# A change to a kernel

A Trainium2 kernel in Tile. Each change is traced through the code before it is run; then its result is given, and at the end why.

## The inputs

From the reference program:

~~~python
D_MODEL = 1024
BATCH = 1
SEQ = 512
DEPTH = 2
N_MIXERS = 3
POOL_WINDOWS = (2, 4, 8, 16)
POOL_GROUPS = len(POOL_WINDOWS)
POOL_GROUP_DIM = D_MODEL // POOL_GROUPS
SGU_CHUNK = 128
SGU_WIDTH = D_MODEL
SGU_HEAD_DIM = 128
SGU_HEADS = SGU_WIDTH // SGU_HEAD_DIM
MLA_HEADS = 16
MLA_Q_LORA = 256
MLA_KV_LORA = 128
MLA_NOPE = 128
MLA_ROPE = 64
MLA_V = 128
ROPE_THETA = 10000.0
Q_BLOCK = 128
D_FF = 4 * D_MODEL
RMS_EPS = 1e-6
LN_EPS = 1e-5
MAX_POS_OFFSET = 4096
N_POOL_LAYERS = len(range(0, DEPTH, N_MIXERS))
N_SGU_LAYERS = len(range(1, DEPTH, N_MIXERS))
N_MLA_LAYERS = len(range(2, DEPTH, N_MIXERS))
DEPTH_2 = 1
HEAD_DIM = 64
D_ATTN = D_MODEL // 2
D_RWKV = D_MODEL - D_ATTN
N_Q_HEADS = D_ATTN // HEAD_DIM
N_KV_HEADS = max(1, N_Q_HEADS // 4)
Q_PER_KV = N_Q_HEADS // N_KV_HEADS
D_KV = N_KV_HEADS * HEAD_DIM
WINDOW = 128
BLOCK = 128
N_BUCKETS = 32
MAX_DISTANCE = 128
N_RWKV_HEADS = D_RWKV // HEAD_DIM
LORA_DECAY = 64
LORA_ICLR = 64
LORA_GATE = 128
def setup_inputs(seed=0):
    out = dict(first_inputs(seed))
    for name, value in second_inputs(seed + 1).items():
        if name != "x":
            out[name + "_2"] = value
    return out
def setup_inputs(seed=0):
    import zlib
    import numpy as np
    out = dict(_drawn_inputs(seed))
    spreads = {}
    factors = {'sgu_ln_g': 2.818,
     'sgu_ln_b': 8.0,
     'norm_mix_post_2': 3.461,
     'norm_ffn_pre_2': 3.413,
     'norm_ffn_post_2': 4.987,
     'sinks_2': 8.0,
     'ln_x_g_2': 4.145,
     'ln_x_b_2': 4.465,
     'conv_b_2': 3.446}
    for name, (base, spread) in spreads.items():
        noise = np.random.default_rng([zlib.crc32(name.encode()), seed]).standard_normal(out[name].shape)
        drawn = base * np.exp(spread * noise) if base else spread * noise
        out[name] = __import__('jax').numpy.asarray(drawn.astype(out[name].dtype))
    for name, factor in factors.items():
        out[name] = (out[name] * factor).astype(out[name].dtype)
    return out
~~~

## The kernel

This version passes the check below. Parts that the changes do not touch are left out, as marked.

~~~python
import math
from contextlib import ExitStack
import concourse.bass as bass
import concourse.tile as tile
from concourse import mybir
F32 = mybir.dt.float32
R32 = mybir.dt.float32r
AF = mybir.ActivationFunctionType
ALU = mybir.AluOpType
AX = mybir.AxisListType
P = 128
T = 512
D = 1024
KD = D // P
class Net:
    def __init__(self, tc, ctx, a):
        self.tc, self.nc, self.ctx, self.a = tc, tc.nc, ctx, a
        self.n = 0
        pool = lambda name, bufs=1, **kw: ctx.enter_context(tc.tile_pool(name=name, bufs=bufs, **kw))
        self.cst = pool("cst")
        self.xp = pool("xp")
        self.wp = pool("wp", 3)
        self.ps = pool("ps", 6, space=bass.MemoryType.PSUM)
        self.pool = pool
    def name(self, s):
        self.n += 1
        return f"{s}_{self.n}"
    def psum(self, tag="mm", bufs=6):
        return self.ps.tile([P, T], F32, tag=tag, bufs=bufs, name=self.name("ps"))
    def xs(self, nm):
        return self.xp.tile([P, T], F32, tag="x", bufs=8, name=self.name(nm))
    def split(self, src, hi, lo):
        self.nc.scalar.activation(hi, src, AF.Copy)
        self.nc.vector.tensor_tensor(out=lo, in0=src, in1=hi.bitcast(F32), op=ALU.subtract)
    def load_w(self, src, a, b):
        nc = self.nc
        raw = self.wp.tile([P, a, b], F32, tag="raw", bufs=2, name=self.name("raw"))
        nc.sync.dma_start(out=raw, in_=src)
        hi = self.wp.tile([P, a, b], R32, tag="whi", name=self.name("whi"))
        lo = self.wp.tile([P, a, b], R32, tag="wlo", name=self.name("wlo"))
        self.split(raw, hi, lo)
        return hi, lo
    def mm3(self, out, w, x, start, stop):
        mm = self.nc.tensor.matmul
        mm(out, w[0], x[0], start=start, stop=False)
        mm(out, w[0], x[1], start=False, stop=False)
        mm(out, w[1], x[0], start=False, stop=stop)
    def act_pair(self, pool, tag, n=T):
        hi = pool.tile([P, n], R32, tag=tag, name=self.name(tag + "h"))
        lo = pool.tile([P, n], R32, tag=tag, name=self.name(tag + "l"))
        return hi, lo
    def scr(self, n=T, tag="s"):
        return self.sp.tile([P, n], F32, tag=tag, name=self.name(tag))
    def setup(self):
        nc, a, cst = self.nc, self.a, self.cst
        self.cn = cst.tile([P, CN_EARLY], F32, name="cn")
        nc.scalar.dma_start(out=self.cn, in_=a["consts"][:, 0:CN_EARLY])
        c0, c1 = CN["ident"]
        self.ident = self.cn[:, c0:c1]
        c0, c1 = CN["ones"]
        self.ones = self.cn[:, c0:c1]
        c0, c1 = CN["poolfix"]
        self.poolfix = self.cn[:, c0:c1]
        self.eps6 = cst.tile([P, 1], F32, name="eps6")
        nc.vector.memset(self.eps6, 1e-6)
        self.eps5 = cst.tile([P, 1], F32, name="eps5")
        nc.vector.memset(self.eps5, 1e-5)
    def load_params(self, rows, key, eng):
        nc = self.nc
        n = sum(ap.shape[0] for _, ap in rows)
        raw = self.sp.tile([P, P], F32, tag="prm", bufs=1, name=f"prm_{key}")
        cols = self.cst.tile([P, n], F32, name=f"pc_{key}")
        at = 0
        where = {}
        for nm, ap in rows:
            eng.dma_start(out=raw[at : at + ap.shape[0], :], in_=ap)
            where[nm] = (at, ap.shape[0])
            at += ap.shape[0]
        ps = self.psum("sm", 2)
        nc.tensor.transpose(ps[:, :n], raw[:n, :], self.ident[:n, :n])
        nc.vector.tensor_copy(cols, ps[:, :n])
        for nm, (o, k) in where.items():
            self.pc[nm] = cols[:, o : o + k]
    def colsum(self, ps, src, r0, r1):
        for b in range(r0 // P, r1 // P):
            self.nc.tensor.matmul(
                ps[:, b : b + 1], src[:, b * P - r0 : (b + 1) * P - r0], self.ones[:, 0:1], start=True, stop=True
            )
    def rstd_from(self, ps_ap, eps, scale, n):
        nc = self.nc
        sd = self.sp.tile([P, n], F32, tag="t", bufs=8, name=self.name("sd"))
        nc.scalar.activation(sd, ps_ap, AF.Sqrt, bias=eps, scale=scale)
        rs = self.sp.tile([P, n], F32, tag="t", bufs=8, name=self.name("rs"))
        nc.vector.reciprocal(rs, sd)
        return rs
    def bcast(self, rs, nb):
        nc = self.nc
        ps = self.psum("sm", 2)
        for b in range(nb):
            dg = self.sp.tile([P, P], F32, tag="dg", bufs=4, name=self.name("dg"))
            nc.vector.tensor_scalar(dg, self.ident, rs[:, b : b + 1], None, op0=ALU.mult)
            nc.tensor.matmul(ps[:, b * P : (b + 1) * P], self.ones, dg, start=True, stop=True)
        return ps
    def sqsum(self, tiles, r0, r1, scale_cols=None):
        nc = self.nc
        acc = self.scr(r1 - r0)
        for k, xk in enumerate(tiles):
            dst = acc if k == 0 else self.scr(r1 - r0)
            if scale_cols is None:
                nc.scalar.activation(dst, xk[:, r0:r1], AF.Square)
            else:
                nc.scalar.activation(dst, xk[:, r0:r1], AF.Square, scale=scale_cols[:, k : k + 1])
            if k:
                nc.vector.tensor_tensor(out=acc, in0=acc, in1=dst, op=ALU.add)
        return acc
    def rms_bcast(self, tiles, r0=0, r1=T):
        nb = (r1 - r0) // P
        acc = self.sqsum(tiles, r0, r1)
        st = self.psum("sm", 2)
        for b in range(nb):
            self.nc.tensor.matmul(st[:, b : b + 1], acc[:, b * P : (b + 1) * P], self.ones[:, 0:1], start=True, stop=True)
        rs = self.rstd_from(st[:, 0:nb], self.eps6, 1.0 / D, nb)
        return self.bcast(rs, nb)
    def ada_unit(self, i, chunk, u):
        nc = self.nc
        col = chunk * D + u * 256
        raw = self.wp.tile([P, KD, 256], F32, tag="raw", bufs=2, name=self.name("ada"))
        nc.sync.dma_start(out=raw, in_=self.a["ada_w"][i, :, col : col + 256].rearrange("(k p) m -> p k m", p=P))
        acc = self.sp.tile([P, 256], F32, tag="adaacc", bufs=2, name=self.name("adaacc"))
        nc.vector.tensor_scalar(acc, raw[:, 0, :], self.cact[:, 0:1], None, op0=ALU.mult)
        for k in range(1, KD):
            nc.vector.scalar_tensor_tensor(acc, raw[:, k, :], self.cact[:, k : k + 1], acc, op0=ALU.mult, op1=ALU.add)
        ps = self.psum("sm", 2)
        for j in range(2):
            nc.tensor.matmul(ps[:, j : j + 1], acc[:, j * P : (j + 1) * P], self.ones[:, 0:1], start=True, stop=True)
        c = chunk * 8 + u * 2
# ... lines 137 to 139 left out
    def ada_chunk(self, i, chunk):
        for u in range(4):
            self.ada_unit(i, chunk, u)
    def mod_chunk(self, i, chunk):
        return self.mod[i][:, chunk * 8 : chunk * 8 + 8]
    def mod_scale(self, i, chunk, g, nm):
        t = self.cst.tile([P, 8], F32, name=f"{nm}{i}")
        self.nc.vector.scalar_tensor_tensor(t, self.mod_chunk(i, chunk), 1.0, g, op0=ALU.add, op1=ALU.mult)
        return t
# ... lines 149 to 193 left out
    def down(self, pend, put):
        w2, hid = pend
        for m in range(KD):
            ps = self.psum()
            s = slice(m * P, (m + 1) * P)
            n = len(hid)
            for kk in range(n):
                w = w2[kk // 2]
                self.mm3(ps, (w[0][:, kk % 2, s], w[1][:, kk % 2, s]), hid[kk], kk == 0, kk == n - 1)
            put(m, ps)
    def load_x(self):
# ... lines 205 to 208 left out
        for b in range(4):
            raw = self.wp.tile([P, D], F32, tag="raw", bufs=2, name=self.name("xraw"))
# ... lines 211 to 219 left out
    def pool_mixer(self, hp, h32, gs):
        nc, a = self.nc, self.a
        pooled = []
        for gi, win in enumerate((2, 4, 8, 16)):
            for j in range(2):
                src = h32[gi * 2 + j]
                cur, s = src, 1
                while s < win:
                    nxt = self.pad.tile([P, 16 + T], F32, tag="pad2", bufs=3, name=self.name("win"))
# ... lines 229 to 239 left out
    def load_sgu_spatial(self):
        nc, a = self.nc, self.a
        raw = self.wp.tile([P, KD, P], F32, tag="raw", bufs=2, name="wsraw")
        nc.sync.dma_start(out=raw, in_=a["sgu_w_s"][0].rearrange("h t s -> t h s"))
        nc.gpsimd.affine_select(
            out=raw, in_=raw, pattern=[[0, KD], [-1, P]], compare_op=ALU.is_ge, fill=0.0, base=0, channel_multiplier=1)
        t32 = self.wp.tile([P, KD, P], F32, tag="raw", bufs=2, name="wst32")
        for q in range(2):
            ps = self.psum("sm", 2)
            for j in range(4):
                nc.tensor.transpose(ps[:, j * P : (j + 1) * P], raw[:, q * 4 + j, :], self.ident)
            nc.scalar.copy(t32[:, q * 4 : q * 4 + 4, :], ps)
        hi = self.wsp.tile([P, KD, P], R32, name="wshi")
        lo = self.wsp.tile([P, KD, P], R32, name="wslo")
        self.split(t32, hi, lo)
        self.ws = (hi, lo)
        self.lng = self.wsp.tile([P, D], F32, name="lng")
        self.lnb = self.wsp.tile([P, D], F32, name="lnb")
        self.bsb = self.wsp.tile([P, D], F32, name="bsb")
# ... lines 259 to 261 left out
    def sgu(self, h, g1):
# ... lines 263 to 265 left out
        st = [self.sp.tile([P, 2, 6], F32, tag="bst", bufs=4, name=f"bst{n}") for n in range(4)]
        mv = self.sp.tile([P, 4, 2], F32, tag="bmv", bufs=1, name="bmv")
        for j in range(2):
# ... lines 269 to 279 left out
            for n in range(4):
                v = self.hid.tile([P, T], F32, tag="hid", name=self.name("v32"))
# ... lines 282 to 287 left out
        nm = self.sp.tile([P, 4], F32, tag="t", bufs=8, name="nm")
# ... lines 289 to 300 left out
        for u in range(4):
            w = self.load_w(w_in[:, u * 256 : (u + 1) * 256].rearrange("(k p) m -> p k m", p=P), KD, 256)
            for m in range(2):
# ... lines 304 to 307 left out
                t = self.hid.tile([P, T], F32, tag="hid", name=self.name("u32"))
# ... lines 309 to 328 left out
    def proj_add(self, w_ap, act, put):
        for u in range(4):
            w = self.load_w(w_ap[:, u * 256 : (u + 1) * 256].rearrange("(k p) m -> p k m", p=P), KD, 256)
            for m in range(2):
                ps = self.psum()
                for k in range(KD):
                    s = slice(m * P, (m + 1) * P)
                    self.mm3(ps, (w[0][:, k, s], w[1][:, k, s]), act[k], k == 0, k == KD - 1)
                put(u * 2 + m, ps)
    def block2_norms(self, hp):
        nc = self.nc
        gf, gp = self.pc["final_g"], self.pc["norm_mix_pre"]
        a1 = self.sqsum(self.x, 0, T)
        a2 = self.sqsum(self.x, 0, T, gf)
        st = self.psum("sm", 2)
        for j, acc in enumerate((a1, a2)):
            for b in range(4):
                nc.tensor.matmul(
                    st[:, j * 4 + b : j * 4 + b + 1], acc[:, b * P : (b + 1) * P], self.ones[:, 0:1], start=True, stop=True)
        t = lambda nm: self.sp.tile([P, 4], F32, tag="t", bufs=8, name=self.name(nm))
        r1 = self.rstd_from(st[:, 0:4], self.eps6, 1.0 / D, 4)
# ... lines 350 to 364 left out
    def rms_plain(self, hp, tiles, g):
        nc = self.nc
        rb = self.rms_bcast(tiles)
        hs = []
        for k in range(KD):
            h32 = self.scr()
            nc.vector.scalar_tensor_tensor(h32, tiles[k], g[:, k : k + 1], rb, op0=ALU.mult, op1=ALU.mult)
            hk = self.act_pair(hp, "h")
            self.split(h32, *hk)
            hs.append(hk)
        return hs
    def post_norm_add(self, tiles, g):
        nc = self.nc
        rb = self.rms_bcast(tiles)
        for k in range(KD):
            t = self.scr()
            nc.vector.scalar_tensor_tensor(t, tiles[k], g[:, k : k + 1], rb, op0=ALU.mult, op1=ALU.mult)
            nc.vector.tensor_tensor(out=self.x[k], in0=self.x[k], in1=t, op=ALU.add)
    def g(self, nm, shape=None):
        return self.mp.tile(shape or [P, T], F32, tag="g", bufs=G_BUFS, name=self.name(nm))
    def ftile(self, src):
        return src
    def mixer_consts(self, c1):
        nc, a = self.nc, self.a
        self.mc = {}
        for nm in ("mask4", "lvl", "hsel", "bd64", "hselT"):
            c0, c1_ = CN[nm]
            t = self.mcp.tile([P, c1_ - c0], F32, name="c_" + nm)
            nc.scalar.dma_start(out=t, in_=a["consts"][:, c0:c1_])
            self.mc[nm] = t
        self.lw = self.g("lw")
        nc.scalar.dma_start(out=self.lw[0:64, :], in_=a["w_decay_up_2"][0])
        nc.scalar.dma_start(out=self.lw[64:128, :], in_=a["w_iclr_up_2"][0])
        self.wg = self.mcp.tile([P, T], F32, name="wg")
        nc.scalar.dma_start(out=self.wg, in_=a["w_gate_up_2"][0])
        self.om = self.mcp.tile([P, 14], F32, name="om")
        nc.vector.tensor_scalar(self.om, self.pc["rwkv_shift_mix"], -1.0, 1.0, op0=ALU.mult, op1=ALU.add)
        self.oka = self.mcp.tile([P, 4], F32, name="oka")
        nc.vector.tensor_scalar(self.oka, self.pc["k_a"], -1.0, 1.0, op0=ALU.mult, op1=ALU.add)
        self.sinkb = self.mcp.tile([P, 8], F32, name="sinkb")
        nc.scalar.dma_start(out=self.sinkb, in_=a["sinks_2"][0].partition_broadcast(P))
        rb = self.scr(8)
        nc.scalar.dma_start(out=rb[0:32, :], in_=a["rel_bias_2"])
        oh = self.scr(384)
        c0, c1_ = CN["onehot"]
        nc.scalar.dma_start(out=oh[0:32, :], in_=a["consts"][0:32, c0:c1_])
        mr = self.scr(384)
        c0, c1_ = CN["winmask"]
        nc.scalar.dma_start(out=mr[0:8, :], in_=a["consts"][0:8, c0:c1_])
        ps = self.psum("sm", 2)
        nc.tensor.matmul(ps[0:8, 0:384], rb[0:32, 0:8], oh[0:32, 0:384], start=True, stop=True)
        f = self.scr(384)
        nc.vector.tensor_tensor(out=f[0:8, :], in0=ps[0:8, 0:384], in1=mr[0:8, :], op=ALU.add)
        self.fd = self.dp.tile([8, P, 384], F32, name="fd")
        nc.sync.dma_start(out=self.fd, in_=f[0:8, :].unsqueeze(1).to_broadcast([8, P, 384]))
    def proj_tile(self, w, m, h):
        ps = self.psum()
        s = slice(m * P, (m + 1) * P)
        for k in range(KD):
            self.mm3(ps, (w[0][:, k, s], w[1][:, k, s]), h[k], k == 0, k == KD - 1)
        return ps
    def mixer_proj(self, h):
        nc, a = self.nc, self.a
        self.pt = {}
        for u in (9, 5, 6, 3, 4, 7, 8, 2, 0, 1):
            w = self.load_w(a["w_in_2"][0, :, u * 256 : (u + 1) * 256].rearrange("(k p) m -> p k m", p=P), KD, 256)
            for m in range(2):
                c = u * 2 + m
                ps = self.proj_tile(w, m, h)
                t = self.xs(f"p{c}_") if c < 4 else self.g(f"p{c}_")
                if c < 6:
                    nc.scalar.copy(t, ps)
                else:
                    nc.scalar.activation(t, ps, AF.Copy, scale=self.om[:, c - 6 : c - 5])
                    nc.vector.scalar_tensor_tensor(
                        t[:, 1:T], ps[:, 0 : T - 1], self.pc["rwkv_shift_mix"][:, c - 6 : c - 5], t[:, 1:T],
                        op0=ALU.mult, op1=ALU.add)
                self.pt[c] = t
            if u == 9:
                t = self.pt[18]
                nc.scalar.activation(t[0:64, :], t[0:64, :], AF.Tanh)
                nc.scalar.activation(self.pt[19], self.pt[19], AF.Sigmoid)
            if u == 6:
                self.rwkv_keys()
                self.inv_tiles()
            if u in (3, 4):
                for j in (0, 1) if u == 3 else (2, 3):
                    self.rwkv_prep(j)
            if u == 4:
                self.small_inverses()
            if u in (7, 8):
                for j in (0, 1) if u == 7 else (2, 3):
                    v = self.pt[14 + j]
                    nc.sync.dma_start(out=self.cd[4, j], in_=v)
                    nc.vector.tensor_tensor(out=self.bonus[j], in0=self.bonus[j], in1=v, op=ALU.mult)
            if u == 2:
                self.attn_kv()
    def inv_tiles(self):
        t = self.wp.tile([P, 2, 32, 32], F32, tag="whi", bufs=3, name="nt")
        self.nt, self.tinv = t[:, 0], t[:, 1]
    def rwkv_keys(self):
        nc = self.nc
        ps = self.psum("sm", 2)
        for j in range(4):
            sq = self.scr()
            nc.scalar.activation(sq, self.pt[10 + j], AF.Square, scale=self.pc["k_k"][:, j : j + 1])
            nc.tensor.matmul(ps[0:8, :], self.mc["hsel"][:, j * 8 : j * 8 + 8], sq, start=j == 0, stop=j == 3)
        self.kn = self.g("kn")
        nc.scalar.activation(self.kn[0:8, :], ps[0:8, :], AF.Sqrt)
        nc.vector.tensor_scalar(self.kn[0:8, :], self.kn[0:8, :], 1e-12, None, op0=ALU.max)
        nc.vector.reciprocal(self.kn[0:8, :], self.kn[0:8, :])
        self.rst = self.g("rst")
        nc.gpsimd.memset(self.rst, 1.0)
        nc.gpsimd.memset(self.rst.rearrange("p (c t) -> p c t", t=CH)[:, :, 0:1], 0.0)
    def rwkv_prep(self, j):
# ... lines 480 to 491 left out
        L = self.scr()
# ... lines 493 to 510 left out
        at = ea
# ... lines 512 to 547 left out
    def small_inverses(self):
        nc = self.nc
        N, B = self.nt, 32
        Tv = self.tinv
        prod = self.wp.tile([P, B * B], F32, tag="wlo", bufs=3, name="prod")
# ... lines 553 to 565 left out
    def attn_kv(self):
# ... lines 567 to 569 left out
        for kv in range(2):
            t = self.mcp.tile([P, 2, T], F32, name=f"kz{kv}")
# ... lines 572 to 575 left out
        ps = self.psum()
# ... lines 577 to 580 left out
    def attention(self, hq):
        nc = self.nc
        bias = self.g("bias")
        for e in range(2):
            src = self.fd[2 * hq + e]
            src = bass.AP(src.tensor, src.offset + 127, [[383, P], [1, 256]])
            nc.sync.dma_start(out=bias[:, e * 256 : e * 256 + 256], in_=src)
        kv = hq // 2
        q, kz = self.pt[hq], self.kz[kv]
        ops = self.psum()
        for n in range(4):
            lo = P if n == 0 else 0
            b3 = lambda t: t.rearrange("p (e k) -> p e k", e=2)[:, :, lo:256]
            ps = self.psum()
            nc.tensor.matmul(
                b3(ps), q[:, n * P : (n + 1) * P], kz[:, :, (n - 1) * P + lo : (n + 1) * P], start=True, stop=True)
            sc = self.scr()
            nc.vector.scalar_tensor_tensor(b3(sc), b3(ps), 0.125, b3(bias), op0=ALU.mult, op1=ALU.add)
            t2 = lambda nm: self.sp.tile([P, 2], F32, tag="t", bufs=8, name=self.name(nm))
            nm, sk, sm = t2("nm"), t2("sk"), t2("sm")
            nc.vector.tensor_reduce(out=nm, in_=b3(sc), axis=AX.X, op=ALU.max)
            sinks = self.sinkb[:, 2 * hq : 2 * hq + 2]
            nc.vector.tensor_tensor(out=nm, in0=nm, in1=sinks, op=ALU.max)
            nc.vector.tensor_scalar(nm, nm, -1.0, None, op0=ALU.mult)
            nc.vector.tensor_tensor(out=sk, in0=sinks, in1=nm, op=ALU.add)
# ... lines 606 to 612 left out
            for e in range(2):
                nc.vector.tensor_scalar(
                    sc[:, e * 256 + lo : e * 256 + 256], sc[:, e * 256 + lo : e * 256 + 256], sm[:, e : e + 1], None,
                    op0=ALU.mult)
            tps = self.psum()
            for e in range(2):
                for b in range(lo // P, 2):
                    s = slice(e * 256 + b * P, e * 256 + (b + 1) * P)
                    nc.tensor.transpose(tps[:, s], sc[:, s], self.ident)
            pT = self.scr()
            nc.scalar.copy(b3(pT), b3(tps))
            for e in range(2):
                for b in range(lo // P, 2):
                    m = n - 1 + b
                    nc.tensor.matmul(
                        ops[e * 64 : e * 64 + 64, n * P : (n + 1) * P],
                        self.vt[:, m * P + kv * 64 : m * P + kv * 64 + 64],
                        pT[:, e * 256 + b * P : e * 256 + (b + 1) * P], start=b == lo // P, stop=b == 1)
        o32 = self.scr()
        nc.scalar.copy(o32, ops)
        pr = self.act_pair(self.mp, "g")
        self.split(o32, *pr)
        self.mixin[hq] = pr
    def rwkv_local(self, c):
        nc = self.nc
        bd = self.wp.tile([P, 4, 4, P], F32, tag="whi", bufs=3, name=self.name("bd"))
        bv = self.g("bv", [P, 4, P])
        nc.gpsimd.memset(bd, 0.0)
        nc.gpsimd.memset(bv, 0.0)
        for e in range(2):
            p = slice(e * 64, e * 64 + 64)
            for kind in range(4):
                nc.sync.dma_start(
                    out=bd[p, :, kind, e * 64 : e * 64 + 64],
                    in_=self.cd[kind, :, p, c * CH : (c + 1) * CH].rearrange("j p t -> p j t"))
            nc.sync.dma_start(
                out=bv[p, :, e * 64 : e * 64 + 64], in_=self.cd[4, :, p, c * CH : (c + 1) * CH].rearrange("j p t -> p j t"))
        tm = self.wp.tile([P, 3, 4, P], F32, tag="raw", bufs=2, name=self.name("tm"))
        for i in range(3):
            ps = self.psum()
            for j in range(4):
                nc.tensor.transpose(ps[:, j * P : (j + 1) * P], bv[:, j, :] if i == 2 else bd[:, j, 2 + i, :], self.ident)
            nc.scalar.copy(tm[:, i], ps.rearrange("p (j m) -> p j m", j=4))
        A = self.wp.tile([P, 4, 4, P], F32, tag="wlo", bufs=3, name=self.name("A"))
        for j in range(4):
            ps = self.psum()
            for i in range(2):
                nc.tensor.matmul(ps[:, i * 256 : i * 256 + 256], bd[:, j, 2 + i, :], bd[:, j, 0:2, :], start=True, stop=True)
            nc.vector.tensor_tensor(out=A[:, j], in0=ps, in1=self.mc["mask4"], op=ALU.mult)
        p3 = lambda t: t.rearrange("p (j m) -> p j m", j=4)
        hs = lambda nm: self.hp.tile([P, 4, P], F32, tag="h", name=self.name(nm))
        T32 = hs("T")
        for e in range(2):
            td = self.td[e]
            nc.sync.dma_start(
                out=T32[e * 64 : e * 64 + 64], in_=bass.AP(td.tensor, td.offset + c * TD_CHUNK, [[T, 64], [1, T]]))
        ps = self.psum()
        for j in range(4):
            nc.tensor.transpose(ps[:, j * P : (j + 1) * P], T32[:, j, :], self.ident)
        U32 = hs("U")
        nc.scalar.copy(U32, p3(ps))
        ps = self.psum()
        for j in range(4):
            nc.tensor.matmul(ps[:, j * P : (j + 1) * P], A[:, j, 0, :], T32[:, j, :], start=True, stop=True)
        X = hs("X")
        nc.vector.tensor_tensor(out=X, in0=p3(ps), in1=self.mc["lvl"].unsqueeze(1).to_broadcast([P, 4, P]), op=ALU.mult)
        ps = self.psum()
        for j in range(4):
            nc.tensor.matmul(ps[:, j * P : (j + 1) * P], X[:, j, :], U32[:, j, :], start=True, stop=True)
        U = hs("U")
        nc.vector.tensor_tensor(out=U, in0=U32, in1=p3(ps), op=ALU.add)
        return bd, tm, A, U
    def rwkv_chain(self, c, loc, Z, gr):
        nc = self.nc
        bd, tm, A, U = loc
        js = (2 * gr, 2 * gr + 1)
        p3 = lambda t: t.rearrange("p (j m) -> p j m", j=2)
        at = lambda ps, j: ps[:, (j % 2) * P : (j % 2 + 1) * P]
        hs = lambda nm: self.hp.tile([P, 2, 2, P], F32, tag="h", name=self.name(nm))
        ps = self.psum()
        for j in js:
            if Z is not None:
                nc.tensor.matmul(at(ps, j), bd[:, j, 0, :], Z[:, j % 2, :], start=True, stop=False)
            nc.tensor.matmul(at(ps, j), A[:, j, 2, :], tm[:, 2, j, :], start=Z is None, stop=True)
        r1ub = hs("r1ub")
        r1, ub = r1ub[:, 0], r1ub[:, 1]
        nc.scalar.copy(r1, p3(ps[:, 0:256]))
        ps = self.psum()
        for j in js:
            nc.tensor.matmul(at(ps, j), U[:, j, :], r1[:, j % 2, :], start=True, stop=True)
        nc.scalar.copy(ub, p3(ps[:, 0:256]))
        Zn = None
        if c < NCH - 1:
            ps = self.psum()
            for j in js:
                nc.tensor.matmul(at(ps, j), tm[:, 0, j, :], ub[:, j % 2, :], start=True, stop=False)
                nc.tensor.matmul(at(ps, j), tm[:, 1, j, :], tm[:, 2, j, :], start=False, stop=True)
            Zt = hs("Z")
            Zn, zf = Zt[:, 0], Zt[:, 1]
# ... lines 712 to 715 left out
            else:
                for j in js:
                    nc.gpsimd.tensor_scalar(zf[:, j % 2, :], Z[:, j % 2, :], fc(j), None, op0=ALU.mult)
                for j in js:
                    nc.vector.scalar_tensor_tensor(
                        Zn[:, j % 2, :], at(ps, j), fc(j), zf[:, j % 2, :], op0=ALU.mult, op1=ALU.add)
        ps = self.psum()
        for j in js:
            if Z is not None:
                nc.tensor.matmul(at(ps, j), Z[:, j % 2, :], bd[:, j, 1, :], start=True, stop=False)
            nc.tensor.matmul(at(ps, j), ub[:, j % 2, :], A[:, j, 1, :], start=Z is None, stop=False)
            nc.tensor.matmul(at(ps, j), tm[:, 2, j, :], A[:, j, 3, :], start=False, stop=True)
# ... lines 728 to 732 left out
    def rwkv_norm(self, t0, t1):
        nc, pc = self.nc, self.pc
        n = t1 - t0
        vps = self.psum("sm", 2)
        ocs = []
        for j in range(4):
            ps = self.psum()
            o = self.ot[:, j, t0:t1]
            nc.tensor.matmul(ps[:, 0:n], self.mc["bd64"], o, start=True, stop=True)
            nc.vector.scalar_tensor_tensor(o, ps[:, 0:n], -1.0 / 64, o, op0=ALU.mult, op1=ALU.add)
            sq = self.scr(n)
            nc.scalar.activation(sq, o, AF.Square)
            nc.tensor.matmul(vps[0:8, 0:n], self.mc["hsel"][:, j * 8 : j * 8 + 8], sq, start=j == 0, stop=j == 3)
        sd = self.scr(n)
        nc.scalar.activation(sd[0:8, :], vps[0:8, 0:n], AF.Sqrt, bias=self.epsg[0:8, :], scale=1.0 / 64)
        nc.vector.reciprocal(sd[0:8, :], sd[0:8, :])
        for j in range(4):
            cs = slice(j * P, (j + 1) * P)
            o = self.ot[:, j, t0:t1]
            rps = self.psum()
            nc.tensor.matmul(rps[:, 0:n], self.mc["hselT"][0:8, cs], sd[0:8, :], start=True, stop=True)
            y = self.scr(n)
            nc.vector.scalar_tensor_tensor(y, o, pc["ln_x_g"][:, j : j + 1], rps[:, 0:n], op0=ALU.mult, op1=ALU.mult)
            nc.vector.scalar_tensor_tensor(
                y, y, pc["ln_x_b"][:, j : j + 1], self.bonus[j][:, t0:t1], op0=ALU.add, op1=ALU.add)
            gps = self.psum()
            nc.tensor.matmul(gps[:, 0:n], self.wg[:, cs], self.pt[19][:, t0:t1], start=True, stop=True)
            nc.vector.tensor_tensor(out=y, in0=y, in1=gps[:, 0:n], op=ALU.mult)
            if t0 == 0:
                self.mixin[4 + j] = self.act_pair(self.mp, "g")
            m = self.mixin[4 + j]
            self.split(y, m[0][:, t0:t1], m[1][:, t0:t1])
    def mixer(self, h, c1):
        nc = self.nc
        self.mixer_consts(c1)
        self.cd = self.dp.tile([5, 4, P, T], F32, name="cd")
        self.f_mid = self.mcp.tile([P, 4, NCH], F32, name="f_mid")
        self.f_car = self.mcp.tile([P, 4, NCH], F32, name="f_car")
        self.epsg = self.mcp.tile([P, 1], F32, name="epsg")
        nc.vector.memset(self.epsg, 64e-5)
        self.bonus = [None] * 4
        self.ad = self.dp.tile([8, 4 * AD_BLOCK], F32, name="ad")
        self.ot = self.mcp.tile([P, 4, T], F32, name="ot")
        self.mixer_proj(h)
        self.mixin = [None] * 8
        Z = [None, None]
        loc = {0: self.rwkv_local(0), 1: self.rwkv_local(1)}
        for c in range(NCH):
            for gr in range(2):
                Z[gr] = self.rwkv_chain(c, loc[c], Z[gr], gr)
            if c in (3, 7):
                self.rwkv_norm((c - 3) * CH, (c + 1) * CH)
            if c + 2 < NCH:
                loc[c + 2] = self.rwkv_local(c + 2)
            if c < 4:
                self.attention(c)
    def ffn2(self, h):
# ... lines 790 to 792 left out
        f = [self.hid.tile([P, T], F32, tag="f", bufs=8, name=f"f{m}") for m in range(KD)]
        def conv(ps, c):
            t = self.scr()
            nc.scalar.activation(t, ps, AF.Identity, scale=cw(2, c), bias=cb[:, c : c + 1])
            for s in (1, 2):
                nc.vector.scalar_tensor_tensor(t[:, s:], ps[:, 0 : T - s], cw(2 - s, c), t[:, s:], op0=ALU.mult, op1=ALU.add)
            return t
# ... lines 800 to 823 left out
                def put(m, ps, first=g == 1):
                    if first:
                        nc.scalar.copy(f[m], ps)
                    else:
                        nc.vector.tensor_tensor(out=f[m], in0=ps, in1=f[m], op=ALU.add)
# ... lines 829 to 832 left out
    def store(self, out):
        nc = self.nc
        for b in range(4):
            for q in range(2):
                ps = self.psum()
                for j in range(4):
                    nc.tensor.transpose(ps[:, j * P : (j + 1) * P], self.x[q * 4 + j][:, b * P : (b + 1) * P], self.ident)
                t = self.scr()
                (nc.scalar.copy if q else nc.vector.tensor_copy)(t, ps)
                nc.sync.dma_start(out=out[0, b * P : (b + 1) * P, q * T : (q + 1) * T], in_=t)
CN = {}
CN_EARLY = 0
G_BUFS = 22
CH = 64
NCH = T // CH
MID = CH // 2 - 1
AD_BLOCK = P * P + P
TD_CHUNK = CH * T + 64
DECAY = math.exp(-0.5)
def make_consts():
    import numpy as np
    parts, at = [], 0
    def put(name, arr):
        nonlocal at
        full = np.zeros((P, arr.shape[1]), np.float32)
        full[: arr.shape[0]] = arr
        CN[name] = (at, at + arr.shape[1])
        at += arr.shape[1]
        parts.append(full)
# ... lines 862 to 867 left out
    put("poolfix", np.tile(fix.reshape(1, 64), (P, 1)))
    global CN_EARLY
    CN_EARLY = at
# ... lines 871 to 888 left out
    put("winmask", np.tile(np.where(inside, 0.0, -1e30)[None, :], (8, 1)))
    return np.concatenate(parts, axis=1).astype(np.float32)
CONSTS = make_consts()
def build(tc, out, stop=99, **a):
    with ExitStack() as ctx:
        n = Net(tc, ctx, a)
        nc = n.nc
        n.sp = n.pool("sp", 8)
        n.hp = n.pool("hp", 16)
        n.pc = {}
        n.setup()
        rows = [
            ("c", a["c"].rearrange("o (r p) -> (o r) p", p=P)),
            ("norm_mix_g", a["norm_mix_g"].rearrange("i (r p) -> (i r) p", p=P)),
# ... lines 903 to 908 left out
        n.cact = n.cst.tile([P, 8], F32, name="cact")
        nc.scalar.activation(n.cact, n.pc["c"], AF.Silu)
        n.mod = [n.cst.tile([P, 48], F32, name=f"mod{i}") for i in range(2)]
# ... lines 912 to 916 left out
        with tc.tile_pool(name="pad", bufs=8) as pad:
            n.pad = pad
            h32 = []
            for k in range(KD):
                xn = n.scr()
                nc.vector.tensor_tensor(out=xn, in0=rb, in1=n.x[k], op=ALU.mult)
                t = pad.tile([P, 16 + T], F32, tag="pad", name=f"hp{k}")
# ... lines 924 to 929 left out
        gs = n.cst.tile([P, 8], F32, name="gs")
# ... lines 931 to 945 left out
        n.td_all = dp0.tile([2, NCH * TD_CHUNK], F32, name="td")
# ... lines 947 to 952 left out
        def dump():
            for k in range(KD):
                nc.sync.dma_start(out=out[k * P : (k + 1) * P, :], in_=n.x[k])
# ... lines 956 to 966 left out
        with ExitStack() as c1:
            n.hid = c1.enter_context(tc.tile_pool(name="hid", bufs=24))
            with tc.tile_pool(name="wsp", bufs=1) as n.wsp:
                units = [(ch, u) for ch in (1, 0, 2, 4, 3, 5) for u in range(4)]
                def extra(g):
                    if g == 0:
                        n.load_sgu_spatial()
                    for ch, u in units[g * 3 : g * 3 + 3]:
                        n.ada_unit(1, ch, u)
# ... lines 976 to 993 left out
        with ExitStack() as c1:
            n.mcp = c1.enter_context(tc.tile_pool(name="mcp", bufs=1))
            n.mp = c1.enter_context(tc.tile_pool(name="mp", bufs=G_BUFS))
            n.dp = c1.enter_context(tc.tile_pool(name="dp", bufs=1, space=bass.MemoryType.DRAM))
            n.xd = n.dp.tile([KD, P, T], F32, name="xd")
            for k in range(KD):
                nc.sync.dma_start(out=n.xd[k], in_=n.x[k])
            n.td = n.td_all
            n.mixer(h, c1)
            if stop in ("attn", "rw"):
                for k in range(4):
                    hi, lo = n.mixin[k + (4 if stop == "rw" else 0)]
                    t = n.scr()
                    nc.vector.tensor_tensor(out=t, in0=hi.bitcast(F32), in1=lo.bitcast(F32), op=ALU.add)
# ... lines 1008 to 1012 left out
            mix = [n.hp.tile([P, T], F32, tag="h", name=f"mix{m}") for m in range(KD)]
# ... lines 1014 to 1016 left out
                return dump()
        with ExitStack() as c1:
            n.hid = c1.enter_context(tc.tile_pool(name="hid2", bufs=16))
            rows = a["conv_w_2"][0].rearrange("j (r p) -> (j r) p", p=P)
            n.load_params([("conv_w0", rows[0:128])], "c", nc.scalar)
            n.load_params([("conv_w1", rows[128:192]), ("conv_b", a["conv_b_2"].rearrange("i (r p) -> (i r) p", p=P))], "d", nc.scalar)
            def cw(j, c):
                i = j * 64 + c
                return (n.pc["conv_w0"] if i < 128 else n.pc["conv_w1"])[:, i % 128 : i % 128 + 1]
# ... lines 1026 to 1030 left out
_INS = [
# ... lines 1032 to 1037 left out
def kernel(**inputs):
# ... lines 1039 to 1043 left out
    for name in _INS + ["consts"]:
        v = CONSTS if name == "consts" else np.ascontiguousarray(inputs[name])
        arrays[f"in_{name}_dram"] = v
        args[name] = nc.dram_tensor(f"in_{name}_dram", v.shape, mybir.dt.from_np(v.dtype), kind="ExternalInput").ap()
    out = nc.dram_tensor("out_0_dram", (1, T, D), F32, kind="ExternalOutput").ap()
# ... lines 1049 to 1053 left out
~~~

## The check

Each version is built for the chip and then run in the instruction-level simulator with its race detector on. The run must end, and the outputs must be finite and agree with the reference within bounds. A version can fail by a data race, a semaphore race, a deadlock, NaN or inf, wrong values, a read of memory that it has not written, or a refusal by the build. The simulator fills memory that was never written with NaN and refuses most reads of bytes that still belong to an earlier tile. Tile gives a tile its slot at its first write; tiles of one tag take their slots in the order in which the code first writes them, while other ready work may be reordered; a deadlock over slots is found when the kernel is built. The race detector takes semaphore waits and drains, with what follows from them, as order. Queue order serves between TensorE's matmuls and transposes, except in the row-tile case below; on another engine it does not order a compute instruction's write after an earlier compute instruction's read, whatever the distance. It also counts as data races, when nothing orders them, two engines on one PSUM bank and 32-partition quadrant, reads included; two matmuls from different row tiles of one tiling mode into one bank and quadrant; and two Pool instructions in which different Q7 cores both read or both write the same 16 partitions, the cores being counted from each operand's start partition. A wait on an engine's compute instruction covers its earlier compute instructions. Most reads of SBUF or PSUM bytes last written under another tensor's name are refused, padding included.

## Change 1, to the kernel above

~~~diff
--- before.py
+++ after.py
@@ -20,12 +20,15 @@
         self.cst = pool("cst")
         self.xp = pool("xp")
         self.wp = pool("wp", 3)
-        self.ps = pool("ps", 6, space=bass.MemoryType.PSUM)
         self.pool = pool
     def name(self, s):
         self.n += 1
         return f"{s}_{self.n}"
-    def psum(self, tag="mm", bufs=6):
+    def psum_pool(self, **tags):
+        self.tags = tags
+        return self.tc.tile_pool(name=self.name("ps"), bufs=1, space=bass.MemoryType.PSUM)
+    def psum(self, tag="mm", bufs=None):
+        bufs = self.tags[tag]
         return self.ps.tile([P, T], F32, tag=tag, bufs=bufs, name=self.name("ps"))
     def xs(self, nm):
         return self.xp.tile([P, T], F32, tag="x", bufs=8, name=self.name(nm))
@@ -76,7 +79,7 @@
             eng.dma_start(out=raw[at : at + ap.shape[0], :], in_=ap)
             where[nm] = (at, ap.shape[0])
             at += ap.shape[0]
-        ps = self.psum("sm", 2)
+        ps = self.psum("sm")
         nc.tensor.transpose(ps[:, :n], raw[:n, :], self.ident[:n, :n])
         nc.vector.tensor_copy(cols, ps[:, :n])
         for nm, (o, k) in where.items():
@@ -95,7 +98,7 @@
         return rs
     def bcast(self, rs, nb):
         nc = self.nc
-        ps = self.psum("sm", 2)
+        ps = self.psum("sm")
         for b in range(nb):
             dg = self.sp.tile([P, P], F32, tag="dg", bufs=4, name=self.name("dg"))
             nc.vector.tensor_scalar(dg, self.ident, rs[:, b : b + 1], None, op0=ALU.mult)
@@ -116,7 +119,7 @@
     def rms_bcast(self, tiles, r0=0, r1=T):
         nb = (r1 - r0) // P
         acc = self.sqsum(tiles, r0, r1)
-        st = self.psum("sm", 2)
+        st = self.psum("sm")
         for b in range(nb):
             self.nc.tensor.matmul(st[:, b : b + 1], acc[:, b * P : (b + 1) * P], self.ones[:, 0:1], start=True, stop=True)
         rs = self.rstd_from(st[:, 0:nb], self.eps6, 1.0 / D, nb)
@@ -130,7 +133,7 @@
         nc.vector.tensor_scalar(acc, raw[:, 0, :], self.cact[:, 0:1], None, op0=ALU.mult)
         for k in range(1, KD):
             nc.vector.scalar_tensor_tensor(acc, raw[:, k, :], self.cact[:, k : k + 1], acc, op0=ALU.mult, op1=ALU.add)
-        ps = self.psum("sm", 2)
+        ps = self.psum("sm")
         for j in range(2):
             nc.tensor.matmul(ps[:, j : j + 1], acc[:, j * P : (j + 1) * P], self.ones[:, 0:1], start=True, stop=True)
         c = chunk * 8 + u * 2
@@ -245,7 +248,7 @@
             out=raw, in_=raw, pattern=[[0, KD], [-1, P]], compare_op=ALU.is_ge, fill=0.0, base=0, channel_multiplier=1)
         t32 = self.wp.tile([P, KD, P], F32, tag="raw", bufs=2, name="wst32")
         for q in range(2):
-            ps = self.psum("sm", 2)
+            ps = self.psum("sm")
             for j in range(4):
                 nc.tensor.transpose(ps[:, j * P : (j + 1) * P], raw[:, q * 4 + j, :], self.ident)
             nc.scalar.copy(t32[:, q * 4 : q * 4 + 4, :], ps)
@@ -340,7 +343,7 @@
         gf, gp = self.pc["final_g"], self.pc["norm_mix_pre"]
         a1 = self.sqsum(self.x, 0, T)
         a2 = self.sqsum(self.x, 0, T, gf)
-        st = self.psum("sm", 2)
+        st = self.psum("sm")
         for j, acc in enumerate((a1, a2)):
             for b in range(4):
                 nc.tensor.matmul(
@@ -380,6 +383,8 @@
             t = self.scr()
             nc.vector.scalar_tensor_tensor(t, tiles[k], g[:, k : k + 1], rb, op0=ALU.mult, op1=ALU.mult)
             nc.vector.tensor_tensor(out=self.x[k], in0=self.x[k], in1=t, op=ALU.add)
+    def as_(self):
+        return self.sp.tile([P, T], F32, tag="s", bufs=8, name=self.name("as"))
     def g(self, nm, shape=None):
         return self.mp.tile(shape or [P, T], F32, tag="g", bufs=G_BUFS, name=self.name(nm))
     def ftile(self, src):
@@ -411,7 +416,7 @@
         mr = self.scr(384)
         c0, c1_ = CN["winmask"]
         nc.scalar.dma_start(out=mr[0:8, :], in_=a["consts"][0:8, c0:c1_])
-        ps = self.psum("sm", 2)
+        ps = self.psum("sm")
         nc.tensor.matmul(ps[0:8, 0:384], rb[0:32, 0:8], oh[0:32, 0:384], start=True, stop=True)
         f = self.scr(384)
         nc.vector.tensor_tensor(out=f[0:8, :], in0=ps[0:8, 0:384], in1=mr[0:8, :], op=ALU.add)
@@ -464,7 +469,7 @@
         self.nt, self.tinv = t[:, 0], t[:, 1]
     def rwkv_keys(self):
         nc = self.nc
-        ps = self.psum("sm", 2)
+        ps = self.psum("sm")
         for j in range(4):
             sq = self.scr()
             nc.scalar.activation(sq, self.pt[10 + j], AF.Square, scale=self.pc["k_k"][:, j : j + 1])
@@ -587,16 +592,16 @@
             nc.sync.dma_start(out=bias[:, e * 256 : e * 256 + 256], in_=src)
         kv = hq // 2
         q, kz = self.pt[hq], self.kz[kv]
-        ops = self.psum()
+        ops = self.psum("at")
         for n in range(4):
             lo = P if n == 0 else 0
             b3 = lambda t: t.rearrange("p (e k) -> p e k", e=2)[:, :, lo:256]
-            ps = self.psum()
+            ps = self.psum("at")
             nc.tensor.matmul(
                 b3(ps), q[:, n * P : (n + 1) * P], kz[:, :, (n - 1) * P + lo : (n + 1) * P], start=True, stop=True)
-            sc = self.scr()
+            sc = self.as_()
             nc.vector.scalar_tensor_tensor(b3(sc), b3(ps), 0.125, b3(bias), op0=ALU.mult, op1=ALU.add)
-            t2 = lambda nm: self.sp.tile([P, 2], F32, tag="t", bufs=8, name=self.name(nm))
+            t2 = lambda nm: self.sp.tile([P, 2], F32, tag="ta", bufs=9, name=self.name(nm))
             nm, sk, sm = t2("nm"), t2("sk"), t2("sm")
             nc.vector.tensor_reduce(out=nm, in_=b3(sc), axis=AX.X, op=ALU.max)
             sinks = self.sinkb[:, 2 * hq : 2 * hq + 2]
@@ -614,12 +619,12 @@
                 nc.vector.tensor_scalar(
                     sc[:, e * 256 + lo : e * 256 + 256], sc[:, e * 256 + lo : e * 256 + 256], sm[:, e : e + 1], None,
                     op0=ALU.mult)
-            tps = self.psum()
+            tps = self.psum("at")
             for e in range(2):
                 for b in range(lo // P, 2):
                     s = slice(e * 256 + b * P, e * 256 + (b + 1) * P)
                     nc.tensor.transpose(tps[:, s], sc[:, s], self.ident)
-            pT = self.scr()
+            pT = self.as_()
             nc.scalar.copy(b3(pT), b3(tps))
             for e in range(2):
                 for b in range(lo // P, 2):
@@ -628,7 +633,7 @@
                         ops[e * 64 : e * 64 + 64, n * P : (n + 1) * P],
                         self.vt[:, m * P + kv * 64 : m * P + kv * 64 + 64],
                         pT[:, e * 256 + b * P : e * 256 + (b + 1) * P], start=b == lo // P, stop=b == 1)
-        o32 = self.scr()
+        o32 = self.as_()
         nc.scalar.copy(o32, ops)
         pr = self.act_pair(self.mp, "g")
         self.split(o32, *pr)
@@ -649,13 +654,13 @@
                 out=bv[p, :, e * 64 : e * 64 + 64], in_=self.cd[4, :, p, c * CH : (c + 1) * CH].rearrange("j p t -> p j t"))
         tm = self.wp.tile([P, 3, 4, P], F32, tag="raw", bufs=2, name=self.name("tm"))
         for i in range(3):
-            ps = self.psum()
+            ps = self.psum("lo")
             for j in range(4):
                 nc.tensor.transpose(ps[:, j * P : (j + 1) * P], bv[:, j, :] if i == 2 else bd[:, j, 2 + i, :], self.ident)
             nc.scalar.copy(tm[:, i], ps.rearrange("p (j m) -> p j m", j=4))
         A = self.wp.tile([P, 4, 4, P], F32, tag="wlo", bufs=3, name=self.name("A"))
         for j in range(4):
-            ps = self.psum()
+            ps = self.psum("lo")
             for i in range(2):
                 nc.tensor.matmul(ps[:, i * 256 : i * 256 + 256], bd[:, j, 2 + i, :], bd[:, j, 0:2, :], start=True, stop=True)
             nc.vector.tensor_tensor(out=A[:, j], in0=ps, in1=self.mc["mask4"], op=ALU.mult)
@@ -666,17 +671,17 @@
             td = self.td[e]
             nc.sync.dma_start(
                 out=T32[e * 64 : e * 64 + 64], in_=bass.AP(td.tensor, td.offset + c * TD_CHUNK, [[T, 64], [1, T]]))
-        ps = self.psum()
+        ps = self.psum("lo")
         for j in range(4):
             nc.tensor.transpose(ps[:, j * P : (j + 1) * P], T32[:, j, :], self.ident)
         U32 = hs("U")
         nc.scalar.copy(U32, p3(ps))
-        ps = self.psum()
+        ps = self.psum("lo")
         for j in range(4):
             nc.tensor.matmul(ps[:, j * P : (j + 1) * P], A[:, j, 0, :], T32[:, j, :], start=True, stop=True)
         X = hs("X")
         nc.vector.tensor_tensor(out=X, in0=p3(ps), in1=self.mc["lvl"].unsqueeze(1).to_broadcast([P, 4, P]), op=ALU.mult)
-        ps = self.psum()
+        ps = self.psum("lo")
         for j in range(4):
             nc.tensor.matmul(ps[:, j * P : (j + 1) * P], X[:, j, :], U32[:, j, :], start=True, stop=True)
         U = hs("U")
@@ -689,7 +694,7 @@
         p3 = lambda t: t.rearrange("p (j m) -> p j m", j=2)
         at = lambda ps, j: ps[:, (j % 2) * P : (j % 2 + 1) * P]
         hs = lambda nm: self.hp.tile([P, 2, 2, P], F32, tag="h", name=self.name(nm))
-        ps = self.psum()
+        ps = self.psum("ch")
         for j in js:
             if Z is not None:
                 nc.tensor.matmul(at(ps, j), bd[:, j, 0, :], Z[:, j % 2, :], start=True, stop=False)
@@ -697,13 +702,13 @@
         r1ub = hs("r1ub")
         r1, ub = r1ub[:, 0], r1ub[:, 1]
         nc.scalar.copy(r1, p3(ps[:, 0:256]))
-        ps = self.psum()
+        ps = self.psum("ch")
         for j in js:
             nc.tensor.matmul(at(ps, j), U[:, j, :], r1[:, j % 2, :], start=True, stop=True)
         nc.scalar.copy(ub, p3(ps[:, 0:256]))
         Zn = None
         if c < NCH - 1:
-            ps = self.psum()
+            ps = self.psum("ch")
             for j in js:
                 nc.tensor.matmul(at(ps, j), tm[:, 0, j, :], ub[:, j % 2, :], start=True, stop=False)
                 nc.tensor.matmul(at(ps, j), tm[:, 1, j, :], tm[:, 2, j, :], start=False, stop=True)
@@ -719,7 +724,7 @@
                 for j in js:
                     nc.vector.scalar_tensor_tensor(
                         Zn[:, j % 2, :], at(ps, j), fc(j), zf[:, j % 2, :], op0=ALU.mult, op1=ALU.add)
-        ps = self.psum()
+        ps = self.psum("ch")
         for j in js:
             if Z is not None:
                 nc.tensor.matmul(at(ps, j), Z[:, j % 2, :], bd[:, j, 1, :], start=True, stop=False)
@@ -733,10 +738,10 @@
     def rwkv_norm(self, t0, t1):
         nc, pc = self.nc, self.pc
         n = t1 - t0
-        vps = self.psum("sm", 2)
+        vps = self.psum("ch")
         ocs = []
         for j in range(4):
-            ps = self.psum()
+            ps = self.psum("lo")
             o = self.ot[:, j, t0:t1]
             nc.tensor.matmul(ps[:, 0:n], self.mc["bd64"], o, start=True, stop=True)
             nc.vector.scalar_tensor_tensor(o, ps[:, 0:n], -1.0 / 64, o, op0=ALU.mult, op1=ALU.add)
@@ -749,13 +754,13 @@
         for j in range(4):
             cs = slice(j * P, (j + 1) * P)
             o = self.ot[:, j, t0:t1]
-            rps = self.psum()
+            rps = self.psum("lo")
             nc.tensor.matmul(rps[:, 0:n], self.mc["hselT"][0:8, cs], sd[0:8, :], start=True, stop=True)
             y = self.scr(n)
             nc.vector.scalar_tensor_tensor(y, o, pc["ln_x_g"][:, j : j + 1], rps[:, 0:n], op0=ALU.mult, op1=ALU.mult)
             nc.vector.scalar_tensor_tensor(
                 y, y, pc["ln_x_b"][:, j : j + 1], self.bonus[j][:, t0:t1], op0=ALU.add, op1=ALU.add)
-            gps = self.psum()
+            gps = self.psum("lo")
             nc.tensor.matmul(gps[:, 0:n], self.wg[:, cs], self.pt[19][:, t0:t1], start=True, stop=True)
             nc.vector.tensor_tensor(out=y, in0=y, in1=gps[:, 0:n], op=ALU.mult)
             if t0 == 0:
@@ -773,8 +778,11 @@
         self.bonus = [None] * 4
         self.ad = self.dp.tile([8, 4 * AD_BLOCK], F32, name="ad")
         self.ot = self.mcp.tile([P, 4, T], F32, name="ot")
-        self.mixer_proj(h)
+        with self.psum_pool(mm=6, sm=2) as self.ps:
+            self.mixer_proj(h)
         self.mixin = [None] * 8
+        cc = self.psum_pool(at=4, lo=2, ch=2)
+        self.ps = c1.enter_context(cc)
         Z = [None, None]
         loc = {0: self.rwkv_local(0), 1: self.rwkv_local(1)}
         for c in range(NCH):
@@ -896,6 +904,8 @@
         n.sp = n.pool("sp", 8)
         n.hp = n.pool("hp", 16)
         n.pc = {}
+        cps = ctx.enter_context(ExitStack())
+        n.ps = cps.enter_context(n.psum_pool(mm=6, sm=2))
         n.setup()
         rows = [
             ("c", a["c"].rearrange("o (r p) -> (o r) p", p=P)),
@@ -999,7 +1009,10 @@
             for k in range(KD):
                 nc.sync.dma_start(out=n.xd[k], in_=n.x[k])
             n.td = n.td_all
-            n.mixer(h, c1)
+            cps.close()
+            with ExitStack() as c2:
+                n.mixer(h, c2)
+            n.ps = ctx.enter_context(n.psum_pool(mm=6, sm=2))
             if stop in ("attn", "rw"):
                 for k in range(4):
                     hi, lo = n.mixin[k + (4 if stop == "rw" else 0)]
~~~

### Trace

1. The diff, hunk by hunk.
 - `Net.__init__` drops the `ps` pool. `psum_pool(**tags)` stores `self.tags` and returns a PSUM pool with `bufs=1`. `psum` now takes `bufs = self.tags[tag]`.
 - `load_params`, `bcast`, `rms_bcast`, `ada_unit`, `load_sgu_spatial`, `block2_norms`, `mixer_consts`, `rwkv_keys`: `psum("sm", 2)` becomes `psum("sm")`.
 - New `as_`: a [P, T] tile of `sp`, tag "s", `bufs=8`.
 - `attention`: tag "at" for `ops`, `ps`, `tps`; `as_` for `sc`, `pT`, `o32`; tag "ta" with 9 slots for the [P, 2] statistics.
 - `rwkv_local`: tag "lo". `rwkv_chain`: tag "ch". `rwkv_norm`: `vps` is "ch"; `ps`, `rps`, `gps` are "lo".
 - `mixer`: `mixer_proj` runs inside `with self.psum_pool(mm=6, sm=2) as self.ps`; a pool at=4, lo=2, ch=2 is then entered on the stack passed as `c1`.
 - `build`: `cps` holds the first PSUM pool and is closed before `n.mixer(h, c2)`; another mm=6, sm=2 pool is entered on `ctx` afterwards.

2. PSUM space. Each tile is [P, 512] F32, 2048 bytes per partition, which is one bank. Pool one: 6 + 2 = 8 banks. Mixer pool: 4 + 2 + 2 = 8 banks. The Trainium skill's PSUM page gives 8 banks of 2 KiB per partition, so each pool fits exactly, and only while no other PSUM pool is open. Order of life: the `cps` pool closes, the projection pool opens and closes, the at/lo/ch pool opens and closes with `c2`, and the last pool opens. No two are open together. The space sum closes.

3. Does a `psum` call meet a tag that `self.tags` lacks? During `build` up to `cps.close()` the tags are mm and sm. Inside `mixer_proj` they are mm and sm again, and `proj_tile`, `rwkv_keys` and the `self.psum()` of `attn_kv` use only those. After `cc = self.psum_pool(at=4, lo=2, ch=2)`, the printed calls of `rwkv_local`, `rwkv_chain`, `rwkv_norm` and `attention` name lo, ch, lo or ch, and at. After the mixer, `down`, `proj_add` and `store` use mm, which the last `psum_pool` restores. No KeyError arises from printed lines. Parts of `rwkv_chain` and `attention` are left out, and nothing is guessed of them.

4. Is `self.ps` an open pool at every call? Until `cps.close()` it is the first pool. After it, `n.mixer(h, c2)` begins, and its first statement after `nc = self.nc` is `self.mixer_consts(c1)`. The line `with self.psum_pool(mm=6, sm=2) as self.ps:` comes later, just around `self.mixer_proj(h)`. Between them `self.ps` still refers to the pool that `cps.close()` ended.

5. Does `mixer_consts` draw from PSUM in that span? It loads `c_mask4` and the rest, builds `om`, `oka` and `sinkb`, then executes `ps = self.psum("sm")`. `self.tags` is still {mm: 6, sm: 2}, so `bufs` is 2 and the call becomes `self.ps.tile([P, T], F32, tag="sm", bufs=2, ...)` on the closed pool. Next come `nc.tensor.matmul(ps[0:8, 0:384], rb[0:32, 0:8], oh[0:32, 0:384], ...)` and a VectorE read of `ps[0:8, 0:384]` into `f`. No printed line reassigns `self.ps` in between, and the path is unconditional. The call is made once per build, on a pool whose context has exited.

6. What can that tile obtain? Closing the pool gives its 8 banks back, and the projection pool opened next takes all 8. A tile of the closed pool therefore has no space reserved for it. A builder that checks its pools stops at the tile request or at placement of its first write. If one did not check, the tile would share a bank with a later pool's tile or would wait for a slot that nothing gives. The Trainium skill does not say which occurs. Every branch starts in the build, and a refusal is the plainest.

7. Slots in the "at" tag. First head, n = 0: `ps` takes slot 0, `tps` slot 1, `ops` slot 2. n = 1: `ps` takes slot 3, `tps` slot 0 after the score read of the first `ps`. n = 3 still has `ops` live and at most two others. `ops` is released by `nc.scalar.copy(o32, ops)`, and the next head's `ops` needs one slot of four. No cycle.

8. Slots in "ch". In `rwkv_chain` the first `ps` is read by the copy to `r1`, the second by the copy to `ub`, the third by the `Zn` update, and the fourth by output lines that are left out. Each is finished before the second request after it needs its slot. In `rwkv_norm`, `vps` holds one "ch" slot over four "lo" tiles and asks for no other "ch" tile until its Sqrt read. `rps` and `gps` occupy both "lo" slots, `rps` being read by the first `y` operation; the next j gets its slot then. For c = 0, a middle c = 3 (with norm) and c = 7 (with norm, no `Zn`) the pattern holds.

9. Slots in "ta". `t2` is called three times per n in the printed lines, so 9 slots cover three trips; n = 3 reuses the first trip's three, whose last use is the `sm` scaling of trip 0. The growth is nine tiny [P, 2] tiles; the full SBUF total cannot be formed, and growth is small. `as_` shares tag "s" with `scr` at 8 slots, the same as the `sp` pool's own number, and its shape is the same as before.

10. Could bank sharing between the pools race? Disjoint concurrent tags have disjoint banks, so the PSUM page's collision between two engines on one bank and quadrant does not arise between tiles of two different tags of a pool. Reuse between properly nested pools goes through releases that Tile tracks. Only the tile of step 5 escapes that bookkeeping.

11. Does closing `cps` under the open `mcp`, `mp` and `dp` pools break nesting? Those are SBUF and DRAM pools, and the PSUM pool is alone in its space. The printed lines do not show whether the builder demands a strict order over all spaces; if it did, that too would be a refusal.

12. Weighing. The new tags, counts and bank totals close. The fault met first is `self.psum("sm")` in `mixer_consts`, issued after `cps.close()` and before the projection pool exists; it happens on every build, before scheduling or simulation. The forecast is that the build will refuse the kernel, with a slot deadlock as the less likely form.

Verdict before the run: the build refuses it (chance of passing: 12 in 100).

### Result

The version was refused by the build.

~~~text
AssertionError: assertion failed: !self.released
  line 1014, in build: n.mixer(h, c2)
  line 772, in mixer: self.mixer_consts(c1)
  line 419, in mixer_consts: ps = self.psum("sm")
  line 32, in psum: return self.ps.tile([P, T], F32, tag=tag, bufs=bufs, name=self.name("ps"))
~~~

## Trying a fix

Step 5 found this fault. The assertion `!self.released` comes from `self.ps.tile` at line 32, reached from `psum("sm")` at line 419 and `mixer_consts` at line 772. The repair must place that request under an open pool; the existing projection pool has the needed tags.

~~~diff
--- before.py
+++ after.py
@@ -770,5 +770,4 @@
     def mixer(self, h, c1):
         nc = self.nc
-        self.mixer_consts(c1)
         self.cd = self.dp.tile([5, 4, P, T], F32, name="cd")
         self.f_mid = self.mcp.tile([P, 4, NCH], F32, name="f_mid")
@@ -780,4 +779,5 @@
         self.ot = self.mcp.tile([P, 4, T], F32, name="ot")
         with self.psum_pool(mm=6, sm=2) as self.ps:
+            self.mixer_consts(c1)
             self.mixer_proj(h)
         self.mixin = [None] * 8
~~~

The `sm` tile of `mixer_consts` now comes from the pool with six `mm` and two `sm` banks, eight in all, and nothing between the old and new call places reads its results. No bank is added. The remaining risk is what the refusal hid: the four `at`, two `lo` and two `ch` slots, left-out PSUM requests, and the last pool entered on `ctx` while SBUF pools are open. The printed counts close, so passing is likely. Chance of passing: 82 in 100.

The patched version passed the check.

The pass confirms that `self.psum("sm")` in `mixer_consts` needed only a live pool, so the patch cures the fault; the patched version was not run on a chip. The scoped pools and all their tag counts stay, and no line of the change is given up. `n.ps = ctx.enter_context(n.psum_pool(mm=6, sm=2))` needed no mending for this check. The run tests the change as a whole, so no single tag count is proven alone.

## Why change 1 failed

The deciding rule comes from the message: a released pool gives no more tiles, even when the tag lookup in `self.tags` succeeds. The order of events comes from the code and is the same on every build. Before the change the same `psum` call was safe, because the `ps` pool was entered on `ctx` in `Net.__init__` and lived for the whole build.

On a chip. The build refuses this version, so no program exists and nothing reaches a chip.

The trace in hindsight. The forecast was right. Step 5, with the order set out in step 4, decided it. The refusal settles step 6's open choice: it falls at the tile request, not at a first write or as a slot deadlock. It also bears on step 11, since `cps.close()` ran without complaint under the open `mcp`, `mp` and `dp` pools; the patched version then built to the end with the last PSUM pool entered on `ctx`. Steps 3, 7, 8 and 9 rest in part on left-out lines or on totals that could not be formed. The refusal came before those counts were tried, and the patched version passed with all of them in place.

To carry over. When a change splits one long-lived pool into several scoped ones behind a shared attribute such as `self.ps`, list every call that draws a tile between one pool's close and the next assignment of the attribute, helper functions included.
